# A change to a kernel

A Trainium2 kernel in Tile for eight cores. Each change is traced through the code before it is run; then its result is given, and at the end why.

## The inputs

From the reference program:

~~~python
D_MODEL = 1024
BATCH = 1
SEQ = 256
DEPTH = 1
SSM_WIDTH = D_MODEL // 2
SSM_GROUP = 16
SSM_GROUPS = SSM_WIDTH // SSM_GROUP
SSM_STATE = 64
DT_MIN = 1e-3
DT_MAX = 1e-1
ATTN_HEADS = 8
HEAD_DIM = 64
ATTN_WIDTH = ATTN_HEADS * HEAD_DIM
MOBA_BLOCK = 256
MOBA_TOPK = 3
Q_CHUNK = 16
D_FF = 4 * D_MODEL
RMS_EPS = 1e-6
NEG_INF = -1e30
IN_COLS = SSM_WIDTH + 3 * ATTN_WIDTH + 2 * D_MODEL
kernel_name = "hybrid_s5_moba_gated_block"
_drawn_inputs = setup_float32
def setup_float32(seed: int = 0) -> dict:
    key = jax.random.key(0)
    ks = jax.random.split(key, 24)
    f32 = jnp.float32
    def nrm(k, shape, scale):
        return jax.random.normal(k, shape, f32) * scale
    def gain(k):
        return 1.0 + 0.01 * jax.random.normal(k, (DEPTH, D_MODEL), f32)
    x = jax.random.normal(ks[0], (BATCH, SEQ, D_MODEL), f32)
    lam_re = -0.5 + 0.01 * jax.random.normal(ks[1], (DEPTH, SSM_GROUPS, SSM_STATE), f32)
    lam_im = (math.pi * jnp.arange(SSM_STATE, dtype=f32))[None, None, :] \
        + 0.01 * jax.random.normal(ks[2], (DEPTH, SSM_GROUPS, SSM_STATE), f32)
    log_dt = jax.random.uniform(ks[3], (DEPTH, SSM_GROUPS), f32,
                                minval=math.log(DT_MIN), maxval=math.log(DT_MAX))
    return {
        "x": x,
        "g_pre_mix": gain(ks[4]),
        "w_in": nrm(ks[5], (DEPTH, D_MODEL, IN_COLS), D_MODEL ** -0.5),
        "lam_re": lam_re,
        "lam_im": lam_im,
        "log_dt": log_dt,
        "b_re": nrm(ks[6], (DEPTH, SSM_GROUPS, SSM_STATE, SSM_GROUP), (2 * SSM_GROUP) ** -0.5),
        "b_im": nrm(ks[7], (DEPTH, SSM_GROUPS, SSM_STATE, SSM_GROUP), (2 * SSM_GROUP) ** -0.5),
        "c_re": nrm(ks[8], (DEPTH, SSM_GROUPS, SSM_GROUP, SSM_STATE), (2 * SSM_STATE) ** -0.5),
        "c_im": nrm(ks[9], (DEPTH, SSM_GROUPS, SSM_GROUP, SSM_STATE), (2 * SSM_STATE) ** -0.5),
        "d_skip": nrm(ks[10], (DEPTH, SSM_WIDTH), 1.0),
        "w_glu": nrm(ks[11], (DEPTH, SSM_WIDTH, SSM_WIDTH), SSM_WIDTH ** -0.5),
        "b_glu": nrm(ks[12], (DEPTH, SSM_WIDTH), 0.01),
        "w_branch_a": nrm(ks[13], (DEPTH, SSM_WIDTH, D_MODEL), SSM_WIDTH ** -0.5),
        "w_branch_b": nrm(ks[14], (DEPTH, ATTN_WIDTH, D_MODEL), ATTN_WIDTH ** -0.5),
        "w_out": nrm(ks[15], (DEPTH, D_MODEL, D_MODEL), D_MODEL ** -0.5),
        "g_post_mix": gain(ks[16]),
        "g_pre_ffn": gain(ks[17]),
        "w_ff1": nrm(ks[18], (DEPTH, D_MODEL, D_FF), D_MODEL ** -0.5),
        "w_ff2": nrm(ks[19], (DEPTH, D_FF, D_MODEL), D_FF ** -0.5),
        "g_post_ffn": gain(ks[20]),
    }
def setup_float32(seed=0):
    import zlib
    import numpy as np
    out = dict(_drawn_inputs(seed))
    spreads = {}
    factors = {'g_pre_mix': 5.971,
     'lam_re': 200.0,
     'b_glu': 62.422,
     'g_post_mix': 200.0,
     'g_pre_ffn': 200.0,
     'g_post_ffn': 200.0,
     'lam_im': 35.56,
     'log_dt': 40.056,
     'b_re': 50.28,
     'b_im': 50.416,
     'c_re': 50.008,
     'c_im': 49.168}
    for name, (base, spread) in spreads.items():
        noise = np.random.default_rng([zlib.crc32(name.encode()), seed]).standard_normal(out[name].shape)
        drawn = base * np.exp(spread * noise) if base else spread * noise
        out[name] = __import__('jax').numpy.asarray(drawn.astype(out[name].dtype))
    for name, factor in factors.items():
        out[name] = (out[name] * factor).astype(out[name].dtype)
    return out
def setup_inputs():
    return {k: jnp.asarray(v).astype(jnp.bfloat16) for k, v in setup_float32(0).items()}
~~~

## The kernel

This version passes the check below. Parts that the changes do not touch are left out, as marked.

~~~python
import math
import concourse.bass as bass
from concourse import mybir
ALL = ("core_a", "core_b", "hbm")
BF = mybir.dt.bfloat16
F32 = mybir.dt.float32
F32R = mybir.dt.float32r
I32 = mybir.dt.int32
OP = mybir.AluOpType
ACTF = mybir.ActivationFunctionType
GROUP = [list(range(8))]
NEG = -1e30
EPS = 1e-6
MAGIC = 12582912.0
TWO_PI = 6.2831849
def input_shard_spec():
    cols = (None, None, ALL)
    return {
        "lam_re": (None, ALL, None),
        "lam_im": (None, ALL, None),
        "log_dt": (None, ALL),
        "b_re": (None, ALL, None, None),
# ... lines 23 to 33 left out
def kernel(tc, ins, outs):
    nc = tc.nc
    V, A, G, T, SP = nc.vector, nc.scalar, nc.gpsimd, nc.tensor, nc.sync
# ... lines 37 to 42 left out
    ):
        def bank(shape, dtype=F32, name="bank"):
            return psp.tile(shape, dtype, name=name, tag="bank")
        def t(shape, dtype=F32, name="t"):
            return sb.tile(shape, dtype, name=name, tag=name)
        def bc(ap, axis, shape):
            return ap.unsqueeze(axis).to_broadcast(shape)
        xn = t([128, 2, 1024], BF, "xn")
# ... lines 51 to 55 left out
        bre = t([128, 2, 16], BF, "bre")
        bim = t([128, 2, 16], BF, "bim")
# ... lines 58 to 63 left out
        A.dma_start(out=li[:], in_=ins["lam_im"][0].rearrange("(i g) p -> (g p) i", g=2))
        A.dma_start(out=lr[:], in_=ins["lam_re"][0].rearrange("(i g) p -> (g p) i", g=2))
        G.dma_start(out=ldt4[:], in_=ins["log_dt"][0:1].to_broadcast([128, 4]))
        G.dma_start(out=gpre_b[:], in_=ins["g_pre_mix"][0].rearrange("(p f) -> p f", f=8))
# ... lines 68 to 70 left out
        wsv = t([128, 8, 2, 64], BF, "wsv")
# ... lines 72 to 74 left out
        dsk_b = t([64, 1], BF, "dsk_b")
# ... lines 76 to 86 left out
        wba = t([128, 4, 128], BF, "wba")
        SP.dma_start(out=wba[:], in_=ins["w_branch_a"][0].rearrange("(p f) n -> p f n", f=4))
        wo = t([128, 1024], BF, "wo")
# ... lines 90 to 112 left out
        warm = t([128, 512], BF, "warm")
        V.memset(warm[:], 0.0)
        warm_ps = pwp.tile([128, 512], F32, name="warm_ps")
        def warmup(n, cols=512):
            for _ in range(n):
                T.matmul(warm_ps[:, 0:cols], warm[:, 0:128], warm[:, 0:cols], start=True, stop=True)
        warmup(6)
        ident = t([128, 128], BF, "ident")
        V.memset(ident[:], 1.0)
        G.affine_select(ident[:], ident[:], [[-1, 128]], OP.is_equal, 0.0, base=0, channel_multiplier=1)
        mneg = t([128, 2], F32, "mneg")
# ... lines 124 to 126 left out
        hpi = t([128, 1], F32, "hpi")
        V.memset(hpi[:], math.pi / 2)
        pcol = t([128, 1], I32, "pcol")
        mv_i = t([128, 72], I32, "mv_i")
        krow = t([128, 256], I32, "krow")
# ... lines 132 to 135 left out
        mag = t([128, 5, 2], F32, "mag")
# ... lines 137 to 141 left out
        pw = t([128, 2, 576], BF, "pw")
# ... lines 143 to 145 left out
        ident_f = t([128, 128], F32, "ident_f")
        V.tensor_copy(ident_f[:], ident[:])
        qtok = t([128, 4], I32, "qtok")
        qtok_f = t([128, 4], F32, "qtok_f")
# ... lines 150 to 152 left out
        mv = t([128, 72], F32, "mv")
# ... lines 154 to 161 left out
        for g in range(2):
            V.tensor_copy(ldt[64 * g : 64 * g + 64, :], ldt4[64 * g : 64 * g + 64, g::2])
        def band(dst_name, src, width, msk):
            o_i = t([128, width], I32, dst_name + "_i")
            V.tensor_scalar(o_i[:], src, msk, None, op0=OP.bitwise_and)
            o_f = t([128, width], F32, dst_name)
            V.tensor_copy(o_f[:], o_i[:])
            return o_f
# ... lines 170 to 174 left out
        ctb = t([128, 2, 192], BF, "ctb")
        V.memset(ctb[:], 0.0)
        mask = t([128, 2, 256], BF, "mask")
# ... lines 178 to 195 left out
        thd = t([128, 2], F32, "thd")
        V.scalar_tensor_tensor(thd[:], li[:], 1 / (2 * math.pi), dt[:], OP.mult, OP.mult)
        lrd = t([128, 2], F32, "lrd")
        lid = t([128, 2], F32, "lid")
        V.tensor_mul(lrd[:], lr[:], rden[:])
        V.tensor_mul(lid[:], li[:], rden[:])
        ss = t([128, 2], F32, "ss")
        junk = t([128, 1024], BF, "junk")
        junk2 = t([128, 1024], BF, "junk2")
        A.activation(junk[:], xn[:, 0, :], ACTF.Square, accum_out=ss[:, 0:1])
        A.activation(junk2[:], xn[:, 1, :], ACTF.Square, accum_out=ss[:, 1:2])
        G.tensor_tensor(mag[:, 1, :], ecst[:], ld[:], OP.pow)
        S3 = [128, 2, 16]
        bl = t([128, 2, 2, 16], F32, "bl")
        tm = t([128, 2, 2, 16], F32, "tm")
        V.tensor_mul(bl[:, 0], bre[:], bc(lrd[:], 2, S3))
        V.tensor_mul(tm[:, 0], bim[:], bc(lid[:], 2, S3))
        arg = t([128, 2, 64], F32, "arg")
        V.tensor_mul(arg[:], bc(mv[:, 8:72], 1, [128, 2, 64]), bc(thd[:], 2, [128, 2, 64]))
        V.tensor_add(bl[:, 0], bl[:, 0], tm[:, 0])
        ms = t([128, 2], F32, "ms")
        V.tensor_scalar(ms[:], ss[:], 1.0 / 1024, EPS, op0=OP.mult, op1=OP.add)
        rstd = t([128, 2], F32, "rstd")
        G.tensor_tensor(rstd[:], ms[:], mneg[:], OP.pow)
        G.tensor_mul(bl[:, 1], bim[:], bc(lrd[:], 2, S3))
        G.tensor_mul(tm[:, 1], bre[:], bc(lid[:], 2, S3))
        G.tensor_sub(bl[:, 1], bl[:, 1], tm[:, 1])
        xpa = bank([128, 4, 256], BF, "xpa")
        xpb = bank([128, 4, 256], BF, "xpb")
        xpc = bank([128, 2, 256], BF, "xpc")
        xp = [xpa[:, k] for k in range(4)] + [xpb[:, k] for k in range(2)] + [xpc[:, k] for k in range(2)]
        for a in range(2):
            for k in (6, 7, 0, 1, 2, 3, 4, 5):
                T.transpose(xp[k][:, 128 * a : 128 * a + 128], xn[:, a, k::8], ident[:])
            if a == 0:
                warmup(1)
        trs = t([128, 2, 2, 8], F32, "trs")
        A.activation(trs[:, 0], args[:], ACTF.Sin, scale=TWO_PI)
        A.activation(trs[:, 1], aabs[:], ACTF.Sin, bias=hpi[:, 0:1], scale=-TWO_PI)
        xg = t([128, 8, 256], F32R, "xg")
        xh = t([128, 8, 256], BF, "xh")
        def x_out(dst, k, eng):
            if eng is A:
                A.activation(dst[:, k, :], xp[k], ACTF.Copy, scale=gpre[:, k : k + 1])
            else:
                V.tensor_scalar(dst[:, k, :], xp[k], gpre[:, k : k + 1], None, op0=OP.mult)
        for k in range(6):
            x_out(xh, k, A)
        rn2 = t([128, 2, 64], F32, "rn2")
        x_out(xh, 6, V)
        x_out(xh, 7, V)
        V.tensor_mul(mag[:, 2, :], mag[:, 1, :], mag[:, 1, :])
        V.tensor_scalar(rn2[:], arg[:], MAGIC, MAGIC, op0=OP.add, op1=OP.subtract)
        V.tensor_mul(mag[:, 3:5, :], mag[:, 1:3, :], bc(mag[:, 2, :], 1, [128, 2, 2]))
        ar = t([128, 2, 5], F32, "ar")
        ai = t([128, 2, 5], F32, "ai")
        wr = t([128, 2, 4], F32, "wr")
        wi = t([128, 2, 4], F32, "wi")
        magv = mag[:].rearrange("p m i -> p i m")
        V.tensor_mul(ar[:], magv, trs[:, 1, :, 0:5])
        V.tensor_mul(ai[:], magv, trs[:, 0, :, 0:5])
# ... lines 257 to 259 left out
        tq = [t(S16, F32, f"tq{j}") for j in range(4)]
        b_r, b_i = bc(bl[:, 0], 2, S16), bc(bl[:, 1], 2, S16)
        w_r, w_i = bc(wr[:], 3, S16), bc(wi[:], 3, S16)
        def blk(tile_, c, lo, hi, off, width):
            v = tile_[lo:hi, c, :].rearrange("p (i s) -> p i s", i=2)[:, :, 0:256]
            return v.rearrange("p i (m x) -> p i m x", m=4)[:, :, :, off : off + width]
        def p_half(c, eng):
            op = OP.subtract if c == 0 else OP.add
            p, q = tq[2 * c], tq[2 * c + 1]
            eng.tensor_tensor(p[:], w_r, (b_r, b_i)[c], OP.mult)
            eng.tensor_tensor(q[:], w_i, (b_i, b_r)[c], OP.mult)
            for g in range(2):
                lo, hi = 64 * g, 64 * g + 64
                eng.tensor_tensor(blk(pw, c, lo, hi, 16 * g, 16), p[lo:hi], q[lo:hi], op)
        p_half(1, G)
        p_half(0, V)
        V.tensor_sub(arg[:], arg[:], rn2[:])
        cexp = t([64, 2, 2, 64], BF, "cexp")
        for g in range(2):
            V.tensor_scalar(cexp[:, :, g, :], cnat[:], cmask[0:64, g : g + 1], None, op0=OP.mult)
        svrb = bank([128, 2, 256], F32, "svrb")
        sv_ps, rb_ps = svrb[:, 0], svrb[:, 1]
        pT = t([64, 2, 2, 4, 128], BF, "pT")
        pt_ps = [bank([64, 2, 4, 128], BF, f"pt_ps{c}") for c in range(2)]
        ct_ps = xpb[:, 3, 0:128].rearrange("p (c q) -> p c q", c=2)
        def p_transpose(c):
            for i in range(2):
                for m in range(4):
                    b0 = 256 * i + 64 * m
                    T.transpose(pt_ps[c][:, i, m, :], pw[:, c, b0 : b0 + 64], ident[:])
        def sv_mm(ks):
            for k in ks:
                T.matmul(sv_ps, wsv[:, k].rearrange("p q c -> p (q c)"), xh[:, k, :], start=(k == 6), stop=(k == 5))
        warmup(2)
        for a in range(2):
            T.matmul(
                rb_ps[:, 128 * a : 128 * a + 128],
                rstd[:, a : a + 1].to_broadcast([128, 128]),
                ident_f[:],
                start=True,
                stop=True,
            )
        warmup(2)
        sv_mm((6, 7, 0, 1, 2, 3))
        p_transpose(0)
        sv_mm((4, 5))
        p_transpose(1)
        for c in range(2):
            T.transpose(ct_ps[:, c, :], cexp[:, c].rearrange("p g q -> p (g q)"), ident[0:64, 0:64])
        rb = t([128, 256], F32, "rb")
        aabs2 = t([128, 2, 64], F32, "aabs2")
        cosb = t([128, 2, 64], F32, "cosb")
        sinb = t([128, 2, 64], F32, "sinb")
        A.copy(rb[:], rb_ps)
        A.activation(aabs2[:], arg[:], ACTF.Abs)
        A.copy(pT[:, 0], pt_ps[0][:])
        ct = t([128, 2, 2, 32], F32, "ct")
        A.copy(ct[:, 0].rearrange("p i h -> p (i h)"), ct_ps[:, 0])
        A.mul(ct[:, 1].rearrange("p i h -> p (i h)"), ct_ps[:, 1], -1.0)
        A.activation(cosb[:], aabs2[:], ACTF.Sin, bias=hpi[:, 0:1], scale=-TWO_PI)
        A.activation(sinb[:], arg[:], ACTF.Sin, scale=TWO_PI)
        x_out(xg, 6, V)
        x_out(xg, 7, V)
        ub = t([64, 256], BF, "ub")
        V.tensor_mul(ub[:], sv_ps[0:64, :], rb[0:64, :])
        V.tensor_copy(pT[:, 1], pt_ps[1][:])
        vvkw = bank([128, 512], F32, "vvkw")
        vv = vvkw[:, 0:256].rearrange("p (i c j) -> p i c j", i=2, c=2)
        kw_ps = vvkw[0:64, 256:512].rearrange("p (d n) -> p d n", d=4)
        for c in range(2):
            for i in range(2):
                for tau in range(4):
                    T.matmul(
                        vv[:, i, c, :],
                        pT[:, c, i, 3 - tau, :],
                        ub[:, 64 * tau : 64 * tau + 64],
                        start=(tau == 0),
                        stop=(tau == 3),
                    )
        for c in range(2):
            V.tensor_copy(ctb[:, c].rearrange("p (i s) -> p i s", i=2)[:, :, 0:32], ct[:, c])
        dsk = t([64, 1], F32, "dsk")
        V.tensor_copy(dsk[:], dsk_b[:])
        dskd = t([64, 64], BF, "dskd")
        V.tensor_scalar(dskd[:], ident_f[0:64, 0:64], dsk[:, 0:1], None, op0=OP.mult)
        for d in range(4):
            for j, (i, c) in enumerate(((0, 0), (0, 1), (1, 0), (1, 1))):
                T.matmul(
# ... lines 348 to 353 left out
            if d == 0:
                T.matmul(kw_ps[:, 0, :], ident[0:64, 0:64], dskd[:], start=False, stop=True)
        kw = t([64, 4, 64], BF, "kw")
        for k in range(4):
            x_out(xg, k, A)
        A.copy(kw[:], kw_ps)
        for k in range(4, 6):
            x_out(xg, k, A)
        wr32 = t([128, 8, 128], F32R, "wr32")
        A.copy(wr32[:], wqk[:].rearrange("p k q c -> p k (q c)"))
        A.preload_act_table(ACTF.Gelu_apprx_tanh)
        for c in range(2):
            G.tensor_copy(rt[:, :, c, 1:64], bc(mag[:, 4, :], 2, [128, 2, 63]))
        nai = t([128, 2, 4], F32, "nai")
        G.tensor_scalar(nai[:], ai[:, :, 1:5], -1.0, None, op0=OP.mult)
        S4 = [128, 2, 4, 32]
        c_r, c_n = bc(ct[:, 0], 2, S4), bc(ct[:, 1], 2, S4)
        a_r1, a_i1, a_n1 = bc(ar[:, :, 1:5], 3, S4), bc(ai[:, :, 1:5], 3, S4), bc(nai[:], 3, S4)
        tz = [t(S4, F32, f"tz{j}") for j in range(4)]
        G.tensor_mul(tz[0][:], a_r1, c_r)
        G.tensor_mul(tz[1][:], a_i1, c_n)
        G.tensor_add(blk(qw, 0, 0, 128, 0, 32), tz[0][:], tz[1][:])
        G.tensor_mul(tz[2][:], a_r1, c_n)
        G.tensor_mul(tz[3][:], a_n1, c_r)
        G.tensor_add(blk(qw, 1, 0, 128, 0, 32), tz[2][:], tz[3][:])
        for a in range(2):
            G.tensor_scalar(mask[:, a, :], krow[:], qtok_f[:, a : a + 1], NEG, op0=OP.is_gt, op1=OP.mult)
        prow = t([128, 128], I32, "prow")
        G.iota(prow[:], [[1, 128]], base=0, channel_multiplier=0)
        sq8 = t([128, 2], F32, "sq8")
        nsq8 = t([128, 2], F32, "nsq8")
        V.tensor_scalar(sq8[:], rstd[:], 0.125, None, op0=OP.mult)
        V.tensor_scalar(nsq8[:], rstd[:], -0.125, None, op0=OP.mult)
        t1 = t([128, 2, 2, 64], F32, "t1")
        t2 = t([128, 2, 2, 64], F32, "t2")
        V.tensor_mul(t1[:], vv, bc(cosb[:], 2, [128, 2, 2, 64]))
        V.tensor_mul(t2[:, :, 0, :], vv[:, :, 1, :], sinb[:])
        V.scalar_tensor_tensor(t2[:, :, 1, :], vv[:, :, 0, :], -1.0, sinb[:], OP.mult, OP.mult)
        V.tensor_add(t1[:], t1[:], t2[:])
        ws_ = t([128, 2, 2, 64], F32, "ws_")
        flat = lambda x: x[:].rearrange("p i c j -> p (i c j)")
        V.tensor_tensor_scan(flat(ws_), flat(rt), flat(t1), 0.0, OP.mult, OP.add)
        u1 = t([128, 2, 2, 64], F32, "u1")
        u2 = t([128, 2, 2, 64], F32, "u2")
        V.tensor_mul(u1[:], ws_[:], bc(cosb[:], 2, [128, 2, 2, 64]))
        V.tensor_mul(u2[:, :, 0, :], ws_[:, :, 1, :], sinb[:])
        V.scalar_tensor_tensor(u2[:, :, 1, :], ws_[:, :, 0, :], -1.0, sinb[:], OP.mult, OP.mult)
        V.tensor_sub(st[:, :, :, 1:65], u1[:], u2[:])
        qk_ps = bank([128, 256], F32, "qk_ps")
        for k in range(8):
            T.matmul(qk_ps[:], wr32[:, k, :], xg[:, k, :], start=(k == 0), stop=(k == 7))
        y_ps = bank([64, 256], F32, "y_ps")
        qf = t([64, 256], F32R, "qf")
        gt = []
        vT = t([64, 256], BF, "vT")
        A.copy(vT[:], svrb[64:128, 0, :])
        def gate_mm(q):
            g_ps = bank([128, 256], F32, "g_ps")
            for k in range(8):
                T.matmul(g_ps[:], wg[:, k, q, :], xh[:, k, :], start=(k == 0), stop=(k == 7))
            return g_ps
        def gate_scale(q, g_ps):
            gs = t([128, 256], F32, f"gs{q}")
            V.tensor_mul(gs[:], g_ps[:], rb[:])
            return gs
        def gate_act(q, gs):
            gh = t([128, 256], F32, f"gh{q}")
            A.activation(gh[:], gs[:], ACTF.Tanh, scale=0.5)
            gt.append(gh)
        for d in range(4):
            T.matmul(
                y_ps[:, 64 * d : 256],
                kw[:, d, :],
                ub[:, 0 : 256 - 64 * d],
                start=(d == 0),
                stop=True,
                skip_group_check=(d > 0),
            )
        g_ps0 = gate_mm(0)
        for tt in range(4):
            for i in range(2):
                for c in range(2):
                    T.matmul(
                        y_ps[:, 64 * tt : 64 * tt + 64],
                        qw[:, c, 256 * i + 64 * tt : 256 * i + 64 * tt + 64],
                        st[:, i, c, 0:64],
                        start=False,
                        stop=True,
                        skip_group_check=True,
                    )
        vall = t([128, 4, 256], BF, "vall")
        yball = t([128, 4, 256], BF, "yball")
        with tc.collective(replica_groups=GROUP, shared_outs=[vall[:], yball[:]], sems=2) as cc:
            rv, ry = cc.sems
            A.copy(qf[:], qk_ps[0:64, :])
            vs = t([64, 256], BF, "vs")
            A.activation(vs[:], y_ps[:], ACTF.Gelu_apprx_tanh)
            A.preload_act_table(ACTF.Exp)
            kf = t([64, 256], F32R, "kf")
            V.tensor_mul(kf[:], qk_ps[64:128, :], rb[64:128, :])
            pT_ps = bank([128, 2, 256], BF, "pT_ps")
            s_ps, pn = [], []
            for a in range(2):
                s_ps.append(bank([128, 256], F32, f"s_ps{a}"))
                T.matmul(s_ps[a][:], ident[:], mask[:, a], start=True, stop=False)
                T.matmul(s_ps[a][:], qf[:, 128 * a : 128 * a + 128], kf[:], start=False, stop=True)
            v_ps = bank([128, 2, 64], BF, "v_ps")
            for a in range(2):
                T.transpose(v_ps[:, a, :], vT[:, 128 * a : 128 * a + 128], ident[0:64, 0:64])
            vn = t([128, 2, 64], BF, "vn")
            g_ps1 = gate_mm(1)
            gs0 = gate_scale(0, g_ps0)
            gate_act(0, gs0)
            for a in range(2):
                mx = t([128, 1], F32, f"mx{a}")
                V.reduce_max(mx[:], s_ps[a][:], axis=mybir.AxisListType.X)
                nb = t([128, 1], F32, f"nb{a}")
                V.tensor_mul(nb[:], mx[:], nsq8[:, a : a + 1])
# ... lines 472 to 483 left out
            SP.dma_start(out=w2[:, 0:2, :], in_=w2s[:, 0:2, :])
            cc.wait_inc(rv, n, acquire=[vall[:]])
            ya = t([128, 4, 256], BF, "ya")
            def glu(fo):
                gl = bank([128, 256], F32, "gl")
                for f in range(4):
                    T.matmul(gl[:], wglu[:, f, fo::4], vall[:, f, :], start=(f == 0), stop=(f == 3))
                tg = t([128, 256], BF, f"tg{fo}")
                A.activation(tg[:], gl[:], ACTF.Tanh, bias=bgluh[:, fo : fo + 1], scale=0.5)
                return tg
            def glu_mul(fo, tg):
                V.scalar_tensor_tensor(ya[:, fo, :], tg[:], 1.0, vall[:, fo, :], OP.add, OP.mult)
            p124 = band("p124", pcol[:], 1, 124)
            r124 = band("r124", prow[:], 128, 124)
            bsum = t([128, 128], F32, "bsum")
            V.tensor_scalar(bsum[:], r124[:], p124[:, 0:1], None, op0=OP.is_equal)
            epsc = t([128, 2], F32, "epsc")
            V.memset(epsc[:, 0:1], EPS)
            for a in range(2):
                V.tensor_scalar(vn[:, a, :], v_ps[:, a, :], rstd[:, a : a + 1], None, op0=OP.mult)
            bgluh = t([128, 4], F32, "bgluh")
            V.tensor_scalar(bgluh[:], bglu_b[:], 0.5, None, op0=OP.mult)
            tgs = [None] * 4
            for a in range(2):
                tgs[a] = glu(a)
                pe, sm = pn[a]
                rs = t([128, 1], F32, f"rs{a}")
                V.reciprocal(rs[:], sm[:])
                pn_ = t([128, 256], BF, f"pn{a}")
                V.tensor_scalar(pn_[:], pe[:], rs[:, 0:1], None, op0=OP.mult)
                for kk in range(2):
                    T.transpose(pT_ps[:, kk, 128 * a : 128 * a + 128], pn_[:, 128 * kk : 128 * kk + 128], ident[:])
            glu_mul(0, tgs[0])
            pTs = t([128, 2, 256], BF, "pTs")
            V.tensor_copy(pTs[:], pT_ps[:])
            tgs[2] = glu(2)
            glu_mul(1, tgs[1])
            yb_ps = bank([64, 256], F32, "yb_ps")
            for kk in range(2):
                T.matmul(yb_ps[:], vn[:, kk, :], pTs[:, kk, :], start=(kk == 0), stop=(kk == 1))
            ybs = t([64, 256], BF, "ybs")
            A.copy(ybs[:], yb_ps[:])
            tgs[3] = glu(3)
            glu_mul(2, tgs[2])
            glu_mul(3, tgs[3])
            gs1 = gate_scale(1, g_ps1)
            gate_act(1, gs1)
            warmup(2)
            n = cc.remote_dma_broadcast_einops(
                yball[:], ybs[:], remote_sem=ry, repeat="R (q f) t -> S (R q) f t", sizes=dict(q=16, f=4)
            )
            cc.wait_inc(ry, n, acquire=[yball[:]])
        def products(name, lhs, rhs_list):
            banks = [[bank([128, 512], F32, f"{name}_{a}{h}") for h in range(2)] for a in range(2)]
            n_m = len(rhs_list)
            for a in range(2):
                for m in range(n_m):
                    for h in range(2):
                        T.matmul(
                            banks[a][h][:],
                            lhs(m)[:, 128 * a : 128 * a + 128],
                            rhs_list[m][:, 512 * h : 512 * h + 512],
                            start=(m == 0),
                            stop=(m == n_m - 1),
                        )
            return banks
        def scatter(cc, sem, part, banks, rcv, scale, after=None):
            n = 0
            for a in range(2):
                V.tensor_scalar(part[:, a, 0:512], banks[a][0][:], scale, None, op0=OP.mult)
                A.mul(part[:, a, 512:1024], banks[a][1][:], scale)
            for a in range(2):
                n += cc.remote_dma_broadcast_einops(
                    rcv[64 * a : 64 * a + 64],
                    part[:, a, :],
                    remote_sem=sem,
                    rearrange="R (S t) (q f) -> S (t q) R f",
                    sizes=dict(q=4, t=16),
                )
            if after is not None:
                after()
            cc.wait_inc(sem, n, acquire=[rcv[:]])
        def summed(rcv):
            s = bank([128, 256], F32, "sum_ps")
            for k in range(8):
                T.matmul(s[:], ident[:], rcv[:, k, :], start=(k == 0), stop=(k == 7))
            return s
        def mean_square(src, name, **kw_):
            jk = t([128, 256], BF, "jk_" + name)
            so = t([128, 1], F32, "so_" + name)
            A.activation(jk[:], src, ACTF.Square, accum_out=so[:, 0:1], **kw_)
            p = bank([128, 1], F32, "ms_ps")
            T.matmul(p[:], bsum[:], so[:], start=True, stop=True)
            return p
        def rsqrt(p, name):
            l = t([128, 1], F32, "l_" + name)
            A.activation(l[:], p[:], ACTF.Ln, bias=epsc[:, 0:1], scale=1.0 / 1024)
            r = t([128, 1], F32, "r_" + name)
            A.activation(r[:], l[:], ACTF.Exp, scale=-0.5)
            return r
        mrcv = t([128, 8, 256], BF, "mrcv")
        with tc.collective(replica_groups=GROUP, shared_outs=[mrcv[:]], sems=1) as cc:
            b_ps = bank([128, 256], F32, "b_ps")
            for f in range(4):
                T.matmul(b_ps[:], wbb[:, f, :], yball[:, f, :], start=(f == 0), stop=(f == 3))
            mb = t([128, 256], F32, "mb")
            V.scalar_tensor_tensor(mb[:], gt[1][:], 1.0, b_ps[:], OP.add, OP.mult)
            a_ps = bank([128, 256], F32, "a_ps")
            for f in range(4):
                T.matmul(a_ps[:], wba[:, f, :], ya[:, f, :], start=(f == 0), stop=(f == 3))
            mg = t([128, 256], F32, "mg")
            V.scalar_tensor_tensor(mg[:], gt[0][:], 1.0, a_ps[:], OP.add, OP.mult)
            mgb = t([128, 256], BF, "mgb")
            V.scalar_tensor_tensor(
                mgb[:].rearrange("p (j t) -> p t j", t=4),
                mb[:].rearrange("p (t j) -> p t j", t=4),
                2.0,
                mg[:].rearrange("p (t j) -> p t j", t=4),
                OP.mult,
                OP.add,
            )
            A.preload_act_table_set("natural_log_exp_and_others")
            warmup(2, 256)
            mpart = t([128, 2, 1024], BF, "mpart")
            banks = products("mx", lambda m: mgb, [wo])
            def last_load():
                G.memset(w2[0:1, 2, 0:1], 0.0)
                SP.dma_start(out=w2[:, 2:4, :], in_=w2s[:, 2:4, :])
            scatter(cc, cc.sems[0], mpart, banks, mrcv, 0.25, after=last_load)
            warmup(9)
        hall = t([128, 2, 8, 128], BF, "hall")
        with tc.collective(replica_groups=GROUP, shared_outs=[hall[:]], sems=2) as cc:
            M_ps = summed(mrcv)
            m_sq = mean_square(M_ps[:], "m")
            Mg = t([128, 256], F32, "Mg")
# ... lines 619 to 641 left out
            for b in range(2):
                cc.wait_inc(cc.sems[b], n[b], acquire=[hall[:, b]])
            warmup(5)
        frcv = t([128, 8, 256], BF, "frcv")
        with tc.collective(replica_groups=GROUP, shared_outs=[frcv[:]], sems=1) as cc:
# ... lines 647 to 652 left out
            f_ps = [bank([128, 256], F32, f"f_ps{m}") for m in range(4)]
            def ff1(b, m):
                for c in range(4):
                    rhs = hall[:, b].rearrange("p r (t c) -> p c r t", c=4)[:, c]
                    T.matmul(
                        f_ps[m][:],
                        w1[:, c, b, 128 * m : 128 * m + 128],
                        rhs,
                        start=(b == 0 and c == 0),
                        stop=(b == 1 and c == 3),
                    )
# ... lines 664 to 680 left out
        with tc.collective(replica_groups=GROUP, shared_outs=[oall[:]], sems=2) as cc:
# ... lines 682 to 696 left out
            for a in range(2):
                cc.wait_inc(cc.sems[a], n[a], acquire=[oall[64 * a : 64 * a + 64]])
        for a in range(2):
            eng = SP if a == 0 else A
# ... lines 701 to 704 left out
~~~

## The check

Each version is built for the chip and then run in the instruction-level simulator with its race detector on. The run must end, and the outputs must be finite and agree with the reference within bounds. A version can fail by a data race, a semaphore race, a deadlock, NaN or inf, wrong values, a read of memory that it has not written, or a refusal by the build. The simulator fills memory that was never written with NaN and refuses most reads of bytes that still belong to an earlier tile. Tile gives a tile its slot at its first write; tiles of one tag take their slots in the order in which the code first writes them, while other ready work may be reordered; a deadlock over slots is found when the kernel is built.

## Change 1, to the kernel above

~~~diff
--- before.py
+++ after.py
@@ -113,7 +113,7 @@
         warm = t([128, 512], BF, "warm")
         V.memset(warm[:], 0.0)
         warm_ps = pwp.tile([128, 512], F32, name="warm_ps")
-        def warmup(n, cols=512):
+        def warmup(n, cols=256):
             for _ in range(n):
                 T.matmul(warm_ps[:, 0:cols], warm[:, 0:128], warm[:, 0:cols], start=True, stop=True)
         warmup(6)
@@ -205,27 +205,31 @@
         A.activation(junk[:], xn[:, 0, :], ACTF.Square, accum_out=ss[:, 0:1])
         A.activation(junk2[:], xn[:, 1, :], ACTF.Square, accum_out=ss[:, 1:2])
         G.tensor_tensor(mag[:, 1, :], ecst[:], ld[:], OP.pow)
+        arg = t([128, 2, 64], F32, "arg")
+        rn2 = t([128, 2, 64], F32, "rn2")
+        ms = t([128, 2], F32, "ms")
+        V.tensor_scalar(ms[:], ss[:], 1.0 / 1024, EPS, op0=OP.mult, op1=OP.add)
+        rstd = t([128, 2], F32, "rstd")
+        G.tensor_tensor(rstd[:], ms[:], mneg[:], OP.pow)
+        G.tensor_mul(arg[:], bc(mv[:, 8:72], 1, [128, 2, 64]), bc(thd[:], 2, [128, 2, 64]))
+        G.tensor_scalar(rn2[:], arg[:], MAGIC, MAGIC, op0=OP.add, op1=OP.subtract)
         S3 = [128, 2, 16]
         bl = t([128, 2, 2, 16], F32, "bl")
         tm = t([128, 2, 2, 16], F32, "tm")
         V.tensor_mul(bl[:, 0], bre[:], bc(lrd[:], 2, S3))
         V.tensor_mul(tm[:, 0], bim[:], bc(lid[:], 2, S3))
-        arg = t([128, 2, 64], F32, "arg")
-        V.tensor_mul(arg[:], bc(mv[:, 8:72], 1, [128, 2, 64]), bc(thd[:], 2, [128, 2, 64]))
+        V.tensor_mul(bl[:, 1], bim[:], bc(lrd[:], 2, S3))
+        V.tensor_mul(tm[:, 1], bre[:], bc(lid[:], 2, S3))
+        V.tensor_mul(mag[:, 2, :], mag[:, 1, :], mag[:, 1, :])
         V.tensor_add(bl[:, 0], bl[:, 0], tm[:, 0])
-        ms = t([128, 2], F32, "ms")
-        V.tensor_scalar(ms[:], ss[:], 1.0 / 1024, EPS, op0=OP.mult, op1=OP.add)
-        rstd = t([128, 2], F32, "rstd")
-        G.tensor_tensor(rstd[:], ms[:], mneg[:], OP.pow)
-        G.tensor_mul(bl[:, 1], bim[:], bc(lrd[:], 2, S3))
-        G.tensor_mul(tm[:, 1], bre[:], bc(lid[:], 2, S3))
-        G.tensor_sub(bl[:, 1], bl[:, 1], tm[:, 1])
+        V.tensor_mul(mag[:, 3:5, :], mag[:, 1:3, :], bc(mag[:, 2, :], 1, [128, 2, 2]))
+        V.tensor_sub(bl[:, 1], bl[:, 1], tm[:, 1])
         xpa = bank([128, 4, 256], BF, "xpa")
         xpb = bank([128, 4, 256], BF, "xpb")
         xpc = bank([128, 2, 256], BF, "xpc")
         xp = [xpa[:, k] for k in range(4)] + [xpb[:, k] for k in range(2)] + [xpc[:, k] for k in range(2)]
         for a in range(2):
-            for k in (6, 7, 0, 1, 2, 3, 4, 5):
+            for k in range(8):
                 T.transpose(xp[k][:, 128 * a : 128 * a + 128], xn[:, a, k::8], ident[:])
             if a == 0:
                 warmup(1)
@@ -241,12 +245,6 @@
                 V.tensor_scalar(dst[:, k, :], xp[k], gpre[:, k : k + 1], None, op0=OP.mult)
         for k in range(6):
             x_out(xh, k, A)
-        rn2 = t([128, 2, 64], F32, "rn2")
-        x_out(xh, 6, V)
-        x_out(xh, 7, V)
-        V.tensor_mul(mag[:, 2, :], mag[:, 1, :], mag[:, 1, :])
-        V.tensor_scalar(rn2[:], arg[:], MAGIC, MAGIC, op0=OP.add, op1=OP.subtract)
-        V.tensor_mul(mag[:, 3:5, :], mag[:, 1:3, :], bc(mag[:, 2, :], 1, [128, 2, 2]))
         ar = t([128, 2, 5], F32, "ar")
         ai = t([128, 2, 5], F32, "ai")
         wr = t([128, 2, 4], F32, "wr")
@@ -263,22 +261,30 @@
         def blk(tile_, c, lo, hi, off, width):
             v = tile_[lo:hi, c, :].rearrange("p (i s) -> p i s", i=2)[:, :, 0:256]
             return v.rearrange("p i (m x) -> p i m x", m=4)[:, :, :, off : off + width]
-        def p_half(c, eng):
-            op = OP.subtract if c == 0 else OP.add
-            p, q = tq[2 * c], tq[2 * c + 1]
-            eng.tensor_tensor(p[:], w_r, (b_r, b_i)[c], OP.mult)
-            eng.tensor_tensor(q[:], w_i, (b_i, b_r)[c], OP.mult)
+        def p_prod(c, eng):
+            eng.tensor_tensor(tq[2 * c][:], w_r, (b_r, b_i)[c], OP.mult)
+            eng.tensor_tensor(tq[2 * c + 1][:], w_i, (b_i, b_r)[c], OP.mult)
+        def p_sum(c, eng):
             for g in range(2):
                 lo, hi = 64 * g, 64 * g + 64
-                eng.tensor_tensor(blk(pw, c, lo, hi, 16 * g, 16), p[lo:hi], q[lo:hi], op)
-        p_half(1, G)
-        p_half(0, V)
-        V.tensor_sub(arg[:], arg[:], rn2[:])
+                eng.tensor_tensor(
+                    blk(pw, c, lo, hi, 16 * g, 16),
+                    tq[2 * c][lo:hi],
+                    tq[2 * c + 1][lo:hi],
+                    OP.subtract if c == 0 else OP.add,
+                )
+        p_prod(1, G)
+        G.tensor_sub(arg[:], arg[:], rn2[:])
+        p_prod(0, V)
+        p_sum(0, V)
         cexp = t([64, 2, 2, 64], BF, "cexp")
+        x_out(xh, 6, V)
+        x_out(xh, 7, V)
+        p_sum(1, V)
         for g in range(2):
             V.tensor_scalar(cexp[:, :, g, :], cnat[:], cmask[0:64, g : g + 1], None, op0=OP.mult)
-        svrb = bank([128, 2, 256], F32, "svrb")
-        sv_ps, rb_ps = svrb[:, 0], svrb[:, 1]
+        sv_ps = bank([128, 256], F32, "sv_ps")
+        rb_ps = warm_ps[:, 256:512]
         pT = t([64, 2, 2, 4, 128], BF, "pT")
         pt_ps = [bank([64, 2, 4, 128], BF, f"pt_ps{c}") for c in range(2)]
         ct_ps = xpb[:, 3, 0:128].rearrange("p (c q) -> p c q", c=2)
@@ -289,8 +295,7 @@
                     T.transpose(pt_ps[c][:, i, m, :], pw[:, c, b0 : b0 + 64], ident[:])
         def sv_mm(ks):
             for k in ks:
-                T.matmul(sv_ps, wsv[:, k].rearrange("p q c -> p (q c)"), xh[:, k, :], start=(k == 6), stop=(k == 5))
-        warmup(2)
+                T.matmul(sv_ps[:], wsv[:, k].rearrange("p q c -> p (q c)"), xh[:, k, :], start=(k == 0), stop=(k == 7))
         for a in range(2):
             T.matmul(
                 rb_ps[:, 128 * a : 128 * a + 128],
@@ -299,34 +304,41 @@
                 start=True,
                 stop=True,
             )
-        warmup(2)
-        sv_mm((6, 7, 0, 1, 2, 3))
+        rb = t([128, 256], F32, "rb")
+        A.copy(rb[:], rb_ps)
+        sv_mm(range(6))
         p_transpose(0)
-        sv_mm((4, 5))
+        sv_mm((6, 7))
         p_transpose(1)
         for c in range(2):
             T.transpose(ct_ps[:, c, :], cexp[:, c].rearrange("p g q -> p (g q)"), ident[0:64, 0:64])
-        rb = t([128, 256], F32, "rb")
         aabs2 = t([128, 2, 64], F32, "aabs2")
         cosb = t([128, 2, 64], F32, "cosb")
         sinb = t([128, 2, 64], F32, "sinb")
-        A.copy(rb[:], rb_ps)
+        x_out(xg, 0, A)
         A.activation(aabs2[:], arg[:], ACTF.Abs)
+        A.activation(cosb[:], aabs2[:], ACTF.Sin, bias=hpi[:, 0:1], scale=-TWO_PI)
+        A.activation(sinb[:], arg[:], ACTF.Sin, scale=TWO_PI)
         A.copy(pT[:, 0], pt_ps[0][:])
         ct = t([128, 2, 2, 32], F32, "ct")
         A.copy(ct[:, 0].rearrange("p i h -> p (i h)"), ct_ps[:, 0])
         A.mul(ct[:, 1].rearrange("p i h -> p (i h)"), ct_ps[:, 1], -1.0)
-        A.activation(cosb[:], aabs2[:], ACTF.Sin, bias=hpi[:, 0:1], scale=-TWO_PI)
-        A.activation(sinb[:], arg[:], ACTF.Sin, scale=TWO_PI)
+        ub = t([64, 256], BF, "ub")
+        dsk = t([64, 1], F32, "dsk")
+        dskd = t([64, 64], BF, "dskd")
+        V.tensor_mul(ub[:], sv_ps[0:64, :], rb[0:64, :])
         x_out(xg, 6, V)
         x_out(xg, 7, V)
-        ub = t([64, 256], BF, "ub")
-        V.tensor_mul(ub[:], sv_ps[0:64, :], rb[0:64, :])
+        V.tensor_copy(dsk[:], dsk_b[:])
         V.tensor_copy(pT[:, 1], pt_ps[1][:])
+        V.tensor_scalar(dskd[:], ident_f[0:64, 0:64], dsk[:, 0:1], None, op0=OP.mult)
+        for c in range(2):
+            V.tensor_copy(ctb[:, c].rearrange("p (i s) -> p i s", i=2)[:, :, 0:32], ct[:, c])
         vvkw = bank([128, 512], F32, "vvkw")
         vv = vvkw[:, 0:256].rearrange("p (i c j) -> p i c j", i=2, c=2)
         kw_ps = vvkw[0:64, 256:512].rearrange("p (d n) -> p d n", d=4)
-        for c in range(2):
+        warmup(3, 256)
+        for c in (1, 0):
             for i in range(2):
                 for tau in range(4):
                     T.matmul(
@@ -336,12 +348,11 @@
                         start=(tau == 0),
                         stop=(tau == 3),
                     )
-        for c in range(2):
-            V.tensor_copy(ctb[:, c].rearrange("p (i s) -> p i s", i=2)[:, :, 0:32], ct[:, c])
-        dsk = t([64, 1], F32, "dsk")
-        V.tensor_copy(dsk[:], dsk_b[:])
-        dskd = t([64, 64], BF, "dskd")
-        V.tensor_scalar(dskd[:], ident_f[0:64, 0:64], dsk[:, 0:1], None, op0=OP.mult)
+        t1 = t([128, 2, 2, 64], F32, "t1")
+        t2 = t([128, 2, 2, 64], F32, "t2")
+        V.tensor_mul(t1[:], vv, bc(cosb[:], 2, [128, 2, 2, 64]))
+        V.tensor_mul(t2[:, :, 0, :], vv[:, :, 1, :], sinb[:])
+        V.scalar_tensor_tensor(t2[:, :, 1, :], vv[:, :, 0, :], -1.0, sinb[:], OP.mult, OP.mult)
         for d in range(4):
             for j, (i, c) in enumerate(((0, 0), (0, 1), (1, 0), (1, 1))):
                 T.matmul(
@@ -354,18 +365,22 @@
             if d == 0:
                 T.matmul(kw_ps[:, 0, :], ident[0:64, 0:64], dskd[:], start=False, stop=True)
         kw = t([64, 4, 64], BF, "kw")
-        for k in range(4):
+        for k in range(1, 4):
             x_out(xg, k, A)
+        x_out(xg, 4, A)
+        x_out(xg, 5, A)
         A.copy(kw[:], kw_ps)
-        for k in range(4, 6):
-            x_out(xg, k, A)
         wr32 = t([128, 8, 128], F32R, "wr32")
         A.copy(wr32[:], wqk[:].rearrange("p k q c -> p k (q c)"))
+        vT = t([64, 256], BF, "vT")
+        A.copy(vT[:], sv_ps[64:128, :])
         A.preload_act_table(ACTF.Gelu_apprx_tanh)
         for c in range(2):
             G.tensor_copy(rt[:, :, c, 1:64], bc(mag[:, 4, :], 2, [128, 2, 63]))
         nai = t([128, 2, 4], F32, "nai")
         G.tensor_scalar(nai[:], ai[:, :, 1:5], -1.0, None, op0=OP.mult)
+        prow = t([128, 128], I32, "prow")
+        G.iota(prow[:], [[1, 128]], base=0, channel_multiplier=0)
         S4 = [128, 2, 4, 32]
         c_r, c_n = bc(ct[:, 0], 2, S4), bc(ct[:, 1], 2, S4)
         a_r1, a_i1, a_n1 = bc(ar[:, :, 1:5], 3, S4), bc(ai[:, :, 1:5], 3, S4), bc(nai[:], 3, S4)
@@ -376,19 +391,8 @@
         G.tensor_mul(tz[2][:], a_r1, c_n)
         G.tensor_mul(tz[3][:], a_n1, c_r)
         G.tensor_add(blk(qw, 1, 0, 128, 0, 32), tz[2][:], tz[3][:])
-        for a in range(2):
-            G.tensor_scalar(mask[:, a, :], krow[:], qtok_f[:, a : a + 1], NEG, op0=OP.is_gt, op1=OP.mult)
-        prow = t([128, 128], I32, "prow")
-        G.iota(prow[:], [[1, 128]], base=0, channel_multiplier=0)
         sq8 = t([128, 2], F32, "sq8")
         nsq8 = t([128, 2], F32, "nsq8")
-        V.tensor_scalar(sq8[:], rstd[:], 0.125, None, op0=OP.mult)
-        V.tensor_scalar(nsq8[:], rstd[:], -0.125, None, op0=OP.mult)
-        t1 = t([128, 2, 2, 64], F32, "t1")
-        t2 = t([128, 2, 2, 64], F32, "t2")
-        V.tensor_mul(t1[:], vv, bc(cosb[:], 2, [128, 2, 2, 64]))
-        V.tensor_mul(t2[:, :, 0, :], vv[:, :, 1, :], sinb[:])
-        V.scalar_tensor_tensor(t2[:, :, 1, :], vv[:, :, 0, :], -1.0, sinb[:], OP.mult, OP.mult)
         V.tensor_add(t1[:], t1[:], t2[:])
         ws_ = t([128, 2, 2, 64], F32, "ws_")
         flat = lambda x: x[:].rearrange("p i c j -> p (i c j)")
@@ -399,14 +403,7 @@
         V.tensor_mul(u2[:, :, 0, :], ws_[:, :, 1, :], sinb[:])
         V.scalar_tensor_tensor(u2[:, :, 1, :], ws_[:, :, 0, :], -1.0, sinb[:], OP.mult, OP.mult)
         V.tensor_sub(st[:, :, :, 1:65], u1[:], u2[:])
-        qk_ps = bank([128, 256], F32, "qk_ps")
-        for k in range(8):
-            T.matmul(qk_ps[:], wr32[:, k, :], xg[:, k, :], start=(k == 0), stop=(k == 7))
-        y_ps = bank([64, 256], F32, "y_ps")
-        qf = t([64, 256], F32R, "qf")
         gt = []
-        vT = t([64, 256], BF, "vT")
-        A.copy(vT[:], svrb[64:128, 0, :])
         def gate_mm(q):
             g_ps = bank([128, 256], F32, "g_ps")
             for k in range(8):
@@ -420,6 +417,8 @@
             gh = t([128, 256], F32, f"gh{q}")
             A.activation(gh[:], gs[:], ACTF.Tanh, scale=0.5)
             gt.append(gh)
+        g_ps0 = gate_mm(0)
+        y_ps = bank([64, 256], F32, "y_ps")
         for d in range(4):
             T.matmul(
                 y_ps[:, 64 * d : 256],
@@ -429,7 +428,6 @@
                 stop=True,
                 skip_group_check=(d > 0),
             )
-        g_ps0 = gate_mm(0)
         for tt in range(4):
             for i in range(2):
                 for c in range(2):
@@ -441,28 +439,38 @@
                         stop=True,
                         skip_group_check=True,
                     )
+        qk_ps = bank([128, 256], F32, "qk_ps")
+        for k in range(8):
+            T.matmul(qk_ps[:], wr32[:, k, :], xg[:, k, :], start=(k == 0), stop=(k == 7))
         vall = t([128, 4, 256], BF, "vall")
         yball = t([128, 4, 256], BF, "yball")
         with tc.collective(replica_groups=GROUP, shared_outs=[vall[:], yball[:]], sems=2) as cc:
             rv, ry = cc.sems
-            A.copy(qf[:], qk_ps[0:64, :])
             vs = t([64, 256], BF, "vs")
             A.activation(vs[:], y_ps[:], ACTF.Gelu_apprx_tanh)
             A.preload_act_table(ACTF.Exp)
+            gs0 = gate_scale(0, g_ps0)
+            for a in range(2):
+                V.tensor_scalar(mask[:, a, :], krow[:], qtok_f[:, a : a + 1], NEG, op0=OP.is_gt, op1=OP.mult)
             kf = t([64, 256], F32R, "kf")
+            qf = t([64, 256], F32R, "qf")
             V.tensor_mul(kf[:], qk_ps[64:128, :], rb[64:128, :])
+            V.tensor_copy(qf[:], qk_ps[0:64, :])
+            V.tensor_scalar(sq8[:], rstd[:], 0.125, None, op0=OP.mult)
+            V.tensor_scalar(nsq8[:], rstd[:], -0.125, None, op0=OP.mult)
             pT_ps = bank([128, 2, 256], BF, "pT_ps")
+            v_ps = bank([128, 2, 64], BF, "v_ps")
             s_ps, pn = [], []
+            for a in range(2):
+                T.transpose(v_ps[:, a, :], vT[:, 128 * a : 128 * a + 128], ident[0:64, 0:64])
             for a in range(2):
                 s_ps.append(bank([128, 256], F32, f"s_ps{a}"))
                 T.matmul(s_ps[a][:], ident[:], mask[:, a], start=True, stop=False)
                 T.matmul(s_ps[a][:], qf[:, 128 * a : 128 * a + 128], kf[:], start=False, stop=True)
-            v_ps = bank([128, 2, 64], BF, "v_ps")
-            for a in range(2):
-                T.transpose(v_ps[:, a, :], vT[:, 128 * a : 128 * a + 128], ident[0:64, 0:64])
             vn = t([128, 2, 64], BF, "vn")
+            for a in range(2):
+                V.tensor_scalar(vn[:, a, :], v_ps[:, a, :], rstd[:, a : a + 1], None, op0=OP.mult)
             g_ps1 = gate_mm(1)
-            gs0 = gate_scale(0, g_ps0)
             gate_act(0, gs0)
             for a in range(2):
                 mx = t([128, 1], F32, f"mx{a}")
@@ -493,19 +501,12 @@
                 return tg
             def glu_mul(fo, tg):
                 V.scalar_tensor_tensor(ya[:, fo, :], tg[:], 1.0, vall[:, fo, :], OP.add, OP.mult)
-            p124 = band("p124", pcol[:], 1, 124)
-            r124 = band("r124", prow[:], 128, 124)
-            bsum = t([128, 128], F32, "bsum")
-            V.tensor_scalar(bsum[:], r124[:], p124[:, 0:1], None, op0=OP.is_equal)
-            epsc = t([128, 2], F32, "epsc")
-            V.memset(epsc[:, 0:1], EPS)
-            for a in range(2):
-                V.tensor_scalar(vn[:, a, :], v_ps[:, a, :], rstd[:, a : a + 1], None, op0=OP.mult)
             bgluh = t([128, 4], F32, "bgluh")
             V.tensor_scalar(bgluh[:], bglu_b[:], 0.5, None, op0=OP.mult)
             tgs = [None] * 4
-            for a in range(2):
-                tgs[a] = glu(a)
+            tgs[0] = glu(0)
+            tgs[1] = glu(1)
+            for a in range(2):
                 pe, sm = pn[a]
                 rs = t([128, 1], F32, f"rs{a}")
                 V.reciprocal(rs[:], sm[:])
@@ -513,25 +514,57 @@
                 V.tensor_scalar(pn_[:], pe[:], rs[:, 0:1], None, op0=OP.mult)
                 for kk in range(2):
                     T.transpose(pT_ps[:, kk, 128 * a : 128 * a + 128], pn_[:, 128 * kk : 128 * kk + 128], ident[:])
-            glu_mul(0, tgs[0])
             pTs = t([128, 2, 256], BF, "pTs")
             V.tensor_copy(pTs[:], pT_ps[:])
             tgs[2] = glu(2)
-            glu_mul(1, tgs[1])
+            glu_mul(0, tgs[0])
             yb_ps = bank([64, 256], F32, "yb_ps")
             for kk in range(2):
                 T.matmul(yb_ps[:], vn[:, kk, :], pTs[:, kk, :], start=(kk == 0), stop=(kk == 1))
             ybs = t([64, 256], BF, "ybs")
-            A.copy(ybs[:], yb_ps[:])
+            A.mul(ybs[:], yb_ps[:], 2.0)
             tgs[3] = glu(3)
-            glu_mul(2, tgs[2])
-            glu_mul(3, tgs[3])
+            for fo in range(1, 4):
+                glu_mul(fo, tgs[fo])
             gs1 = gate_scale(1, g_ps1)
             gate_act(1, gs1)
-            warmup(2)
+            A.preload_act_table_set("natural_log_exp_and_others")
+            a_ps = bank([128, 256], F32, "a_ps")
+            for f in range(4):
+                T.matmul(a_ps[:], wba[:, f, :], ya[:, f, :], start=(f == 0), stop=(f == 3))
+            def gated(gate, src, name):
+                m_ = t([128, 256], BF, name)
+                V.scalar_tensor_tensor(
+                    m_[:].rearrange("p (j t) -> p t j", t=4),
+                    gate[:].rearrange("p (t j) -> p t j", t=4),
+                    1.0,
+                    src[:].rearrange("p (t j) -> p t j", t=4),
+                    OP.add,
+                    OP.mult,
+                )
+                return m_
+            mga = gated(gt[0], a_ps, "mga")
             n = cc.remote_dma_broadcast_einops(
                 yball[:], ybs[:], remote_sem=ry, repeat="R (q f) t -> S (R q) f t", sizes=dict(q=16, f=4)
             )
+            mxb = [[bank([128, 512], F32, f"mx_{a}{h}") for h in range(2)] for a in range(2)]
+            def mix(src, last):
+                for a in range(2):
+                    for h in range(2):
+                        T.matmul(
+                            mxb[a][h][:],
+                            src[:, 128 * a : 128 * a + 128],
+                            wo[:, 512 * h : 512 * h + 512],
+                            start=not last,
+                            stop=last,
+                        )
+            mix(mga, False)
+            p124 = band("p124", pcol[:], 1, 124)
+            r124 = band("r124", prow[:], 128, 124)
+            bsum = t([128, 128], F32, "bsum")
+            V.tensor_scalar(bsum[:], r124[:], p124[:, 0:1], None, op0=OP.is_equal)
+            epsc = t([128, 2], F32, "epsc")
+            V.memset(epsc[:, 0:1], EPS)
             cc.wait_inc(ry, n, acquire=[yball[:]])
         def products(name, lhs, rhs_list):
             banks = [[bank([128, 512], F32, f"{name}_{a}{h}") for h in range(2)] for a in range(2)]
@@ -586,30 +619,14 @@
             b_ps = bank([128, 256], F32, "b_ps")
             for f in range(4):
                 T.matmul(b_ps[:], wbb[:, f, :], yball[:, f, :], start=(f == 0), stop=(f == 3))
-            mb = t([128, 256], F32, "mb")
-            V.scalar_tensor_tensor(mb[:], gt[1][:], 1.0, b_ps[:], OP.add, OP.mult)
-            a_ps = bank([128, 256], F32, "a_ps")
-            for f in range(4):
-                T.matmul(a_ps[:], wba[:, f, :], ya[:, f, :], start=(f == 0), stop=(f == 3))
-            mg = t([128, 256], F32, "mg")
-            V.scalar_tensor_tensor(mg[:], gt[0][:], 1.0, a_ps[:], OP.add, OP.mult)
-            mgb = t([128, 256], BF, "mgb")
-            V.scalar_tensor_tensor(
-                mgb[:].rearrange("p (j t) -> p t j", t=4),
-                mb[:].rearrange("p (t j) -> p t j", t=4),
-                2.0,
-                mg[:].rearrange("p (t j) -> p t j", t=4),
-                OP.mult,
-                OP.add,
-            )
-            A.preload_act_table_set("natural_log_exp_and_others")
+            mgb = gated(gt[1], b_ps, "mgb")
             warmup(2, 256)
+            mix(mgb, True)
             mpart = t([128, 2, 1024], BF, "mpart")
-            banks = products("mx", lambda m: mgb, [wo])
             def last_load():
                 G.memset(w2[0:1, 2, 0:1], 0.0)
                 SP.dma_start(out=w2[:, 2:4, :], in_=w2s[:, 2:4, :])
-            scatter(cc, cc.sems[0], mpart, banks, mrcv, 0.25, after=last_load)
+            scatter(cc, cc.sems[0], mpart, mxb, mrcv, 0.25, after=last_load)
             warmup(9)
         hall = t([128, 2, 8, 128], BF, "hall")
         with tc.collective(replica_groups=GROUP, shared_outs=[hall[:]], sems=2) as cc:
~~~

### Trace

1. The diff in order.
   - `warmup` default goes to 256 columns of `warm_ps`.
   - `arg` and `rn2` move to G. The `bl[:, 1]` products move to V, and the `mag` products move earlier.
   - Transposes run `for k in range(8)`.
   - `p_half` splits into `p_prod` and `p_sum`. `x_out(xh, 6/7, V)` moves later.
   - `svrb` becomes `sv_ps`, and `rb_ps` becomes `warm_ps[:, 256:512]`. `sv_mm` starts at k=0 and stops at k=7.
   - `A.copy(rb)`, `cosb`, `sinb`, `ub`, `dsk` and `ctb` are reordered. The `vv` loop runs `(1, 0)`, and the `t1`/`t2` products precede the kw matmuls.
   - `vT` and `prow` move up. `mask`, `sq8` and `nsq8` move down, `mask` to V.
   - Order is now `g_ps0`, `y_ps`, `qk_ps`. `qf` goes to V, and `v_ps`/`vn` move earlier.
   - `ybs` is doubled. `a_ps`, `mga` and a first `mix` enter the first collective; `mgb` and the second `mix` stay in the next.

2. Does a warm-up overwrite `rb_ps`? The six first warm-ups and the `warmup(1)` write `warm_ps[:, 0:256]`. The two rb matmuls write columns 256:384 and 384:512, each `start=True, stop=True`. The Trainium skill's PSUM page says that a starting matmul clears bits over the whole 2 KiB bank, not data, so the second leaves the first's values. `A.copy(rb[:], rb_ps)` is traced directly after. The later `warmup(3, 256)` starts on the same bank but names columns 0:256, and nothing accumulates on the rb columns.

3. Can `A.copy(rb)` meet a warm-up in that bank? `rb_ps` is a view of the tile `warm_ps`, so Tile sees one tensor and serializes a ScalarE read and a TensorE write of one bank. Between them the PE works on `sv_ps` and `pt_ps`, which are other tiles. Ordered.

4. Does `sv_ps` accumulate correctly? The calls are `sv_mm(range(6))`, then `p_transpose(0)`, then `sv_mm((6, 7))`. k=0 starts, k=1 to 5 add, the transposes write `pt_ps[0]`, and k=6 and 7 add with the stop at 7. No other start lands in the bank. Slices 6 and 7 of `xh` come from V after `p_sum(0, V)`, which needs nothing from the PE beyond `xn` transposes. The group closes.

5. Is the S5 arithmetic unchanged? For c=1, G makes `tq[2]=w_r*b_i` and `tq[3]=w_i*b_r`, and V adds them. For c=0, V makes `w_r*b_r` and `w_i*b_i` and subtracts. Each g uses halves 0:64 and 64:128, both inputs in one quadrant. `mag[:, 2]` reads `mag[:, 1]` from G's pow; `mag[:, 3:5]` reads `mag[:, 1:3]`, both written before. `bl[:, 1]` is still `bim*lrd - bre*lid`.

6. Does the MAGIC rounding survive on G? `arg` is an SBUF fp32 tile, and so are `mv` and `thd`. The GPSIMD page gives fp32 for its ordinary elementwise path; whether the value between the two ops is rounded the same way it does not say. An fp32 path rounds `arg + MAGIC` to an integer. `G.tensor_sub(arg, arg, rn2)` follows, and A reads `arg` for Abs and Sin only after that trace position. All operands are SBUF, so G can access them. A slight doubt remains, small.

7. Does bank `vvkw` stay coherent? The groups for c=1, i=0, 1 and then c=0 each run tau 0..3 without interleaving, so each start clears only finished groups' bits. V now reads `vv` before the kw matmuls in the trace, so Tile makes those matmuls wait for `t1`/`t2`. Is there a cycle? V's `t1` and `t2` need `cosb` and `sinb`, which A makes before `pT` and before `A.copy(kw)`; `ctb` sits on V before `t1`. None needs a kw matmul. Lines 348 to 353 are left out but unaltered. No cycle.

8. Is there a slot deadlock on tag `bank`? The pool's size is left out. The first writes run `xpa, xpb, xpc, sv_ps, pt_ps0, pt_ps1, vvkw`: seven, the same number as with `svrb`. Next `g_ps0` and `y_ps` can take the two `pt_ps` slots, freed by the `pT` copies that `vv` already needed. `qk_ps` can take `xpc`'s, freed by V's `x_out(xg, 6/7)`.
   Then come `v_ps, s_ps0, s_ps1, g_ps1`, with `g_ps0, y_ps, qk_ps`: seven again, even if none of the latter was released. Releases of `g_ps0`, `y_ps` and `qk_ps` come from V and A and need no later PE work.

9. The rest of the bank order: `gl0, gl1, pT_ps, gl2, yb_ps, gl3, a_ps`, then four `mx`. `g_ps1` is held until `gate_scale(1)`, which needs `gl3`'s tanh; with `g_ps1` live the other six turn over by Tanh, `pTs` and `ybs` copies. At `mix(mga, False)`, `mga` has released `a_ps`, and V's queue has passed `gs1`. Four `mx` banks plus `b_ps` make five in the next collective, so the long hold does not starve it.

10. Does the split accumulation in `mxb` hold? Four banks, each filled by one 512-column fp32 matmul with `start=True, stop=False` in the first `mix`, then one with `start=False, stop=True`. `b_ps` and `warmup(2, 256)` use other banks, so the bits stay set and the second adds. `scatter` reads after that.

11. Is the mixed value the same? Before: `2*(gt1+1)*b + (gt0+1)*a`. Now `ybs` is doubled by `A.mul(..., 2.0)`, exact in bf16, so `b_ps` is doubled, and the two gated terms are summed by the PE. Both use the same `(t j)` to `(j t)` permutation. Only two bf16 roundings replace one. `gt[0]` is appended by `gate_act(0)` before `mga`. In the printed lines `yball` feeds only `b_ps`.

12. Are moved operands written in time? `bgluh` precedes `glu(0)`. `sq8`/`nsq8` precede `nb`. `mask` is written by V before the `s_ps` matmuls; its int32 `krow` is converted to fp32 by V, and the scalar is fp32. `qf` on V reads PSUM and writes SBUF, one PSUM input. `vn` reads `v_ps` after both transposes. `prow` precedes `r124`; `bsum` and `epsc` precede `mean_square` and `rsqrt`. `vT` reads `sv_ps[64:128]` after k=7.

13. Collective and tables: the `ry` broadcast still follows `ybs`, its `n` still meets one `wait_inc`, and `rv` is untouched. The earlier `natural_log_exp` preload follows the last printed Tanh. `mb`, `mg` (1 KiB each) go and `mga` (512 bytes) comes, so SBUF does not grow there.

14. Forecast: no fault is established. The riskiest new access is `rb_ps` inside `warm_ps`, closed by the 256-column default and the copy of the same tile before further warm-ups. Residual doubt sits with the unseen pool size and G's two-op rounding. A pass is expected.

Verdict before the run: it passes the check (chance of passing: 86 in 100).

### Result

The version passed the check.

## Why change 1 passed

A near version read memory that it had not written, or went out of bounds:

~~~text
concourse.bass_interp.WorkerFailure: Worker process crashed during simulation: 1 (exit code 1), 2 (exit code 1), 3 (exit code 1), 4 (exit code 1), 5 (exit code 1), 6 (exit code 1), 7 (exit code 1), 8 (exit code 1)
Worker 1 raised RuntimeError: Attempt to read data for sbuf tensor xg_289 (id: 73) accessed memory that's uninitialized
(The other workers' errors are in this exception's `raised`, and on stderr.)
~~~

From that version to this one:

~~~diff
--- before.py
+++ after.py
@@ -328,4 +328,6 @@
         dskd = t([64, 64], BF, "dskd")
         V.tensor_mul(ub[:], sv_ps[0:64, :], rb[0:64, :])
+        x_out(xg, 6, V)
+        x_out(xg, 7, V)
         V.tensor_copy(dsk[:], dsk_b[:])
         V.tensor_copy(pT[:, 1], pt_ps[1][:])
~~~

`xg` has eight slices, and `qk_ps` reads all of them through `xg[:, k, :]` for k in 0 to 7. In this version the writes are spread out: `x_out(xg, 0, A)` before the Abs, `x_out(xg, 6, V)` and `x_out(xg, 7, V)` after `ub`, `for k in range(1, 4)` on A, then `x_out(xg, 4, A)` and `x_out(xg, 5, A)`. Counted, that is 0; 6 and 7; 1, 2, 3; 4 and 5: every slice once, all traced before the `qk_ps` loop.

The near version differs only by lacking the two V lines. Slices 6 and 7 then have no writer, the simulator leaves them NaN, and its message names the tile: "sbuf tensor xg_289 ... accessed memory that's uninitialized". The only printed reader of `xg` is the `qk_ps` matmul, so the read is that one at k=6, likely; the message does not name the instruction.

The deciding rule, from the check and the message, is that a plain matmul's read of never-written bytes is refused. Tile orders a read after the writers traced before it and cannot supply a missing one.

The similar calls `x_out(xh, 6, V)` and `x_out(xh, 7, V)` fill another tile and would not help. In the kernel before the change the same two `xg` lines stood ahead of `ub`.

The trace in hindsight. The verdict was sound, but the place that the near run exposes was not counted. Step 12, on moved operands, lists `bgluh`, `sq8`, `mask`, `qf`, `vn`, `prow` and `vT` and leaves out `xg`, although the change rearranges its writers: slice 0 alone, then 6 and 7, then 1 to 5 in adjacent lines. Step 8 names `x_out(xg, 6/7)` only as what frees the slot of `xpc`.

False, step 5: "both inputs in one quadrant"; the halves 0:64 and 64:128 each span two 32-partition quadrants, and the true fact is that both inputs start in the same one.

False, step 9: `gate_scale(1)` does not need the tanh of `gl3`; it reads only `g_ps1` and `rb`, and only the printed order on V puts it behind `glu_mul(3)`.

False, step 10: "512-column fp32 matmul"; `mga`, `mgb` and `wo` are bf16 tiles, and only the output banks are fp32.

Steps 8 and 9 rested on an unseen pool size, step 7 partly on left-out kw lines; the pass settles the slots, and the values in the simulator only. The chip was not run.

To carry over. When a change scatters the per-slice writes of one tile over several loops and engines, list the slice indices written before the first full read and check that each appears, under that tile's name and not a sibling's.
